# A change to a kernel

A Trainium2 kernel in Tile. Each change is traced through the code before it is run; then its result is given, and at the end why.

## The inputs

From the reference program:

~~~python
D_MODEL = 1024
BATCH = 1
SEQ = 1024
DEPTH = 1
CHUNK = 64
Q_BLOCK = 128
PLE_DIM = 256
GDN_HEADS = 4
GDN_DK = 128
GDN_DV = 128
GDN_CONV = 4
MLA_HEADS = 4
MLA_NOPE = 128
MLA_ROPE = 64
MLA_V = 128
MLA_Q_LORA = 384
MLA_KV_LORA = 256
ROPE_THETA = 10000.0
D_FF = 2816
FFN_CONV = 3
ALPHA = (2.0 * DEPTH) ** 0.25
BETA = (8.0 * DEPTH) ** -0.25
NORM_EPS = 1e-6
GDN_QK = GDN_HEADS * GDN_DK
GDN_VW = GDN_HEADS * GDN_DV
D_IN = 2 * GDN_QK + 2 * GDN_VW + 2 * GDN_HEADS + MLA_Q_LORA + MLA_KV_LORA + MLA_ROPE
D_MIX = GDN_VW + MLA_HEADS * MLA_V
kernel_name = "hybrid_gdn_mla_convffn_deepnorm"
_drawn_inputs = setup_inputs
def setup_inputs(seed: int = 0) -> dict:
    key = jax.random.key(seed)
    ks = jax.random.split(key, 24)
    f32 = jnp.float32
    L = DEPTH
    def nrm(k, shape, scale):
        return jax.random.normal(k, shape, f32) * scale
    dt = jnp.exp(jax.random.uniform(ks[5], (L, GDN_HEADS), f32, math.log(1e-3), math.log(1e-1)))
    return {
        "x": nrm(ks[0], (BATCH, SEQ, D_MODEL), 1.0),
        "p": nrm(ks[1], (L, BATCH, SEQ, PLE_DIM), 1.0),
        "w_in": nrm(ks[2], (L, D_MODEL, D_IN), D_MODEL ** -0.5),
        "gdn_conv_w": nrm(ks[3], (L, GDN_CONV, 2 * GDN_QK + GDN_VW), GDN_CONV ** -0.5),
        "gdn_a_log": jnp.log(jax.random.uniform(ks[4], (L, GDN_HEADS), f32, 1.0, 16.0)),
        "gdn_dt_bias": dt + jnp.log(-jnp.expm1(-dt)),
        "gdn_norm_g": 1.0 + nrm(ks[6], (L, GDN_DV), 0.02),
        "mla_q_norm_g": 1.0 + nrm(ks[7], (L, MLA_Q_LORA), 0.02),
        "mla_w_q_up": nrm(ks[8], (L, MLA_Q_LORA, MLA_HEADS * (MLA_NOPE + MLA_ROPE)), MLA_Q_LORA ** -0.5),
        "mla_kv_norm_g": 1.0 + nrm(ks[9], (L, MLA_KV_LORA), 0.02),
        "mla_w_kv_up": nrm(ks[10], (L, MLA_KV_LORA, MLA_HEADS * (MLA_NOPE + MLA_V)), MLA_KV_LORA ** -0.5),
        "w_out": nrm(ks[11], (L, D_MIX, D_MODEL), BETA * D_MIX ** -0.5),
        "ln1_g": 1.0 + nrm(ks[12], (L, D_MODEL), 0.02),
        "ln1_b": nrm(ks[13], (L, D_MODEL), 0.02),
        "ffn_w_up": nrm(ks[14], (L, D_MODEL, 2 * D_FF), D_MODEL ** -0.5),
        "ffn_conv_w": nrm(ks[15], (L, FFN_CONV, 2 * D_FF), FFN_CONV ** -0.5),
        "ffn_conv_b": nrm(ks[16], (L, 2 * D_FF), 0.01),
        "ffn_w_down": nrm(ks[17], (L, D_FF, D_MODEL), BETA * D_FF ** -0.5),
        "ple_w_gate": nrm(ks[18], (L, D_MODEL, D_MODEL), D_MODEL ** -0.5),
        "ple_b_gate": nrm(ks[19], (L, D_MODEL), 0.01),
        "ple_w_proj": nrm(ks[20], (L, PLE_DIM, D_MODEL), BETA * PLE_DIM ** -0.5),
        "ln2_g": 1.0 + nrm(ks[21], (L, D_MODEL), 0.02),
        "ln2_b": nrm(ks[22], (L, D_MODEL), 0.02),
    }
def setup_inputs(seed=0):
    import zlib
    import numpy as np
    out = dict(_drawn_inputs(seed))
    spreads = {}
    factors = {'gdn_a_log': 2.87,
     'gdn_norm_g': 39.16,
     'mla_q_norm_g': 8.0,
     'mla_kv_norm_g': 8.0,
     'ln1_g': 2.844,
     'ln1_b': 2.722,
     'ffn_conv_b': 8.0,
     'ple_b_gate': 200.0,
     'ln2_g': 20.707,
     'ln2_b': 21.331}
    for name, (base, spread) in spreads.items():
        noise = np.random.default_rng([zlib.crc32(name.encode()), seed]).standard_normal(out[name].shape)
        drawn = base * np.exp(spread * noise) if base else spread * noise
        out[name] = __import__('jax').numpy.asarray(drawn.astype(out[name].dtype))
    for name, factor in factors.items():
        out[name] = (out[name] * factor).astype(out[name].dtype)
    return out
~~~

## The kernel

This version passes the check below. Parts that the changes do not touch are left out, as marked.

~~~python
import heapq
from contextlib import ExitStack
import numpy as np
import concourse.bass as bass
import concourse.tile as tile
from concourse import mybir
from concourse._compat import with_exitstack
F32 = mybir.dt.float32
F32R = mybir.dt.float32r
I32 = mybir.dt.int32
AF = mybir.ActivationFunctionType
ALU = mybir.AluOpType
AX = mybir.AxisListType
P = 128
SEQ = 1024
D = 1024
NH = 4
NTB = SEQ // P
NKT = D // P
# ... lines 20 to 24 left out
O_CKV = 2440
O_KR = 2696
ALPHA = 2.0 ** 0.25
EPS = 1e-6
# ... lines 29 to 34 stand in the diff
    ident = np.eye(P, dtype=np.float32)
    utri = (i[:, None] <= i[None, :]).astype(np.float32)
    trist = (i[:, None] > i[None, :]).astype(np.float32)
    mask = np.where(i[None, :] <= i[:, None], 0.0, -BIG).astype(np.float32)
    ones = np.ones((P, P), np.float32)
    mats = np.concatenate([ident, utri, trist, ones, mask], axis=1)
    inv = (10000.0 ** (-np.arange(0, 64, 2, dtype=np.float64) / 64.0)).astype(np.float32)
    ang = np.arange(SEQ, dtype=np.float32)[None, :] * inv[:, None]
    cos = np.cos(ang.astype(np.float64)).astype(np.float32)
    sin = np.sin(ang.astype(np.float64)).astype(np.float32)
    rope = np.stack([np.tile(cos, (4, 1)), np.tile(sin, (4, 1))])
    return np.ascontiguousarray(mats), np.ascontiguousarray(rope)
@with_exitstack
def hybrid_block_kernel(
    ctx: ExitStack,
    tc: tile.TileContext,
    x, p, w_in, gdn_conv_w, gdn_a_log, gdn_dt_bias, gdn_norm_g, mla_q_norm_g, mla_w_q_up,
    mla_kv_norm_g, mla_w_kv_up, w_out, ln1_g, ln1_b, ffn_w_up, ffn_conv_w, ffn_conv_b,
    ffn_w_down, ple_w_gate, ple_b_gate, ple_w_proj, ln2_g, ln2_b, c_mats, c_rope, out,
):
    nc = tc.nc
    xf, pf, of = x[0], p[0, 0], out[0]
    cpool = ctx.enter_context(tc.tile_pool(name="cpool", bufs=1))
    sb = ctx.enter_context(tc.tile_pool(name="sb", bufs=1))
    tiny = ctx.enter_context(tc.tile_pool(name="tiny", bufs=2))
    psum = ctx.enter_context(tc.tile_pool(name="psum", bufs=2, space=bass.MemoryType.PSUM))
    BUFS = {"s": 45, "gt": 16, "gp": 10, "raw": 3, "whi": 3, "wlo": 3}
    def sbuf(tag, shape, name, dt=F32):
        return sb.tile(shape, dt, tag=tag, bufs=BUFS[tag], name=name)
    def S(name, shape=None, dt=F32):
        return sbuf("s", shape or [P, 512], name, dt)
    def SR(name, shape=None):
        return S(name, shape, F32R)
    def H(name, shape=None, dt=F32):
        return sbuf("gt", shape or [P, 512], name, dt)
    def HR(name, shape=None):
        return H(name, shape, F32R)
    def A(name):
        return psum.tile([P, 1024], F32, tag="A", name=name)
    def B(name, shape=None):
        return psum.tile(shape or [P, 512], F32, tag="B", name=name)
    def G(name, shape=None):
        return psum.tile(shape or [P, 512], F32, tag="G", name=name)
    def T(name, n, dt=F32):
        return tiny.tile([P, n], dt, tag=name, name=name, bufs=1 if n >= 32 else 2)
    def f32(ap):
        return ap.bitcast(F32)
    clock, events, order, pins = [0.0], [], [0], [True]
    def spawn(gen, delay=0.0):
        order[0] += 1
        heapq.heappush(events, (clock[0] + delay, order[0], gen))
    def hop():
        t, _, gen = heapq.heappop(events)
        clock[0] = max(clock[0], t)
        wait = next(gen, None)
        if wait is not None:
            spawn(gen, wait)
    def go():
        while events and events[0][0] <= clock[0]:
            hop()
    def until(cond):
        while not cond():
            hop()
    def finish():
        while events:
            hop()
    def pin(ins, cost=0.0):
        clock[0] += cost
        if pins[0]:
            tc.keep_in_program_order(ins)
    class Ordered:
        def __init__(self, engine):
            self.engine = engine
        def __getattr__(self, name):
            f = getattr(self.engine, name)
# ... lines 110 to 116 stand in the diff
        pin(nc.tensor.matmul(o, a, b, start=start, stop=stop), max(0.02, n * k / 2370.0))
    def tr(o, a, i):
        pin(nc.tensor.transpose(o, a, i), 0.107)
    def split(hi, lo, src, sub=None):
        act.copy(hi, src)
        (sub or dve).tensor_tensor(lo, src, f32(hi), op=ALU.subtract)
    def load_w(src, shape, name):
        raw = sbuf("raw", shape, f"{name}_raw")
        if not isinstance(src, (list, tuple)):
            src = [(raw, src)]
# ... lines 127 to 133 stand in the diff
        hi = sbuf("whi", shape, f"{name}_hi", F32R)
# ... lines 135 to 148 stand in the diff
            for w, r, n in ((w_hi, r_hi, 0), (w_lo, r_hi, 1), (w_hi, r_lo, 2)):
                for k in range(nk):
                    mm(o, w(k), r(k, i), start=n == 0 and k == 0, stop=n == 2 and k == nk - 1)
                    go()
    def rsqrt(y, v, n):
        t = T(f"rs_t{n}", n, I32)
        a = T(f"rs_a{n}", n)
        dve.tensor_single_scalar(t, v.bitcast(I32), 1, op=ALU.logical_shift_right)
        dve.tensor_scalar(y.bitcast(I32), t, -1.0, float(0x5F3759DF), op0=ALU.mult, op1=ALU.add)
        for _ in range(3):
            dve.tensor_mul(a, v, y)
# ... lines 160 to 166 stand in the diff
    dve.tensor_copy(matr[:, 1], utri)
    dve.tensor_copy(matr[:, 2], mats[:, 4])
    identr, utrir, maskr = (matr[:, i] for i in range(3))
# ... lines 170 to 176 stand in the diff
    gab = cpool.tile([P, 8], F32, name="gab")
    nc.gpsimd.dma_start(out=gab[:, 0:4], in_=gdn_dt_bias.partition_broadcast(P).rearrange("p o h -> p (o h)"))
    nc.gpsimd.dma_start(out=gab[:, 4:8], in_=gdn_a_log.partition_broadcast(P).rearrange("p o h -> p (o h)"))
    junk = cpool.tile([P, P], F32, name="junk")
# ... lines 181 to 186 left out
    jobs += [(f"ckv{f}", [(O_CKV + f * P, P)]) for f in range(2)]
    jobs += [(f"cq{f}", [(O_CQ + f * P, P)]) for f in range(3)]
    w_of = [[] for _ in jobs]
    def prepare_job(j, wait):
        name, cols = jobs[j]
        src, at = [], 0
        for c0, n in cols:
# ... lines 194 to 200 stand in the diff
        load_x(t)
# ... lines 202 to 226 stand in the diff
            for t in range(4):
                tr(ps[:, t * P:(t + 1) * P], xr[4 + t][:, k * P:(k + 1) * P], ident)
# ... lines 229 to 235 stand in the diff
        tr(pv, rows1, ident[0:54, 0:54])
        dve.tensor_copy(vec1, pv)
        yield 0
    spawn(vectors(), 10.0)
    def run_half(j, ps, hf):
        until(lambda: len(w_of[j]) == 2 and xh[-1][hf] is not None)
        hi, lo = w_of[j]
        m = hi.shape[2]
        mm3([ps[0:m, hf * 512:hf * 512 + 512]], NKT, lambda k: hi[:, k], lambda k: lo[:, k],
            lambda k, i: xh[k][hf], lambda k, i: xl[k][hf])
    def run_job(j, post):
        ps = A(jobs[j][0])
        for hf in range(2):
            if hf == 0 and j + 2 < len(jobs) and j > 0:
                spawn(prepare_job(j + 2, 4.0))
            run_half(j, ps, hf)
        for hf in range(2):
# ... lines 253 to 257 left out
    krr = [S("krr0", [64, 512]), S("krr1", [64, 512])]
    abT = [S("abT0", [8, 512]), S("abT1", [8, 512])]
    done = set()
# ... lines 261 to 266 left out
    def gates():
# ... lines 268 to 270 left out
        xa = T("xa", NTB * NH).rearrange("p (t h) -> p t h", h=NH)
        ua = T("ua", NTB * NH).rearrange("p (t h) -> p t h", h=NH)
        za = T("za", NTB * NH).rearrange("p (t h) -> p t h", h=NH)
        z2 = T("z2", NTB * NH).rearrange("p (t h) -> p t h", h=NH)
        bexp = T("bexp", NTB * NH).rearrange("p (t h) -> p t h", h=NH)
        act.activation(bexp, abp[:, :, 4:8], AF.Exp, scale=-1.0)
        dve.tensor_scalar_add(bexp, bexp, 1.0)
        dve.reciprocal(beta, bexp)
        dve.tensor_tensor(xa, abp[:, :, 0:4], gab[:, None, 0:4].broadcast_to([P, NTB, NH]), op=ALU.add)
        dve.scalar_tensor_tensor(ua, xa, -1.0, xa, op0=ALU.mult, op1=ALU.min)
        act.activation(ua, ua, AF.Exp)
        dve.tensor_scalar_add(za, ua, 2.0)
        dve.reciprocal(za, za)
        dve.tensor_mul(za, za, ua)
        dve.tensor_mul(z2, za, za)
        dve.tensor_scalar(tmp32, z2, 2.0 / 15.0, 2.0 / 13.0, op0=ALU.mult, op1=ALU.add)
        for c in (11.0, 9.0, 7.0, 5.0, 3.0, 1.0):
            dve.tensor_mul(tmp32, tmp32, z2)
# ... lines 289 to 296 stand in the diff
        yield 7.0
        cum = B("cum", [P, 3, NTB * NH])
        g_flat = g_t.rearrange("p t h -> p (t h)")
        mm(cum[:, 0], utri, g_flat, start=True, stop=True)
        mm(cum[:, 1], trist, g_flat, start=True, stop=True)
        mm(cum[:, 2], ones, g_flat, start=True, stop=True)
        act.activation(gs[:, 2:5].rearrange("p a t h -> p a (t h)"), cum, AF.Exp)
        dve.scalar_tensor_tensor(nbe, beta, -1.0, egc, op0=ALU.mult, op1=ALU.mult)
        yield 0.5
        done.add("gates")
    kd_d = tc.dram_tile([NTB, P, 512], F32, name="kd_d")
    et_d = tc.dram_tile([NTB, P, 512], F32, name="et_d")
    qv_d = tc.dram_tile([3, NH, P, SEQ], F32, name="qv_d")
    l_d = tc.dram_tile([NTB, NH, P * P], F32, name="l_d")
    tb_d = tc.dram_tile([P, 1024], F32, name="tb_d")
    ub_d = tc.dram_tile([P, 1024], F32, name="ub_d")
    def heads(ap):
        return ap.rearrange("p (h c) -> p h c", c=P)
# ... lines 315 to 321 left out
    def conv_half(f, y, ps, hf, then):
        taps = [vec1[:, (3 - i) * 12 + f:(3 - i) * 12 + f + 1] for i in range(4)]
        act.activation(y, ps[:, hf * 512:hf * 512 + 512], AF.Identity, scale=taps[0])
        yield 0.8
        for i in range(1, 4):
            lo_t = i if hf == 0 else 0
            d, s = y[:, lo_t:512], ps[:, hf * 512 + lo_t - i:hf * 512 + 512 - i]
            dve.scalar_tensor_tensor(d, s, taps[i], d, op0=ALU.mult, op1=ALU.add)
            yield 1.0
        while "decay" not in done:
            yield 0.5
        act.activation(y, y, AF.Silu)
        yield 0.7
        yield from then()
    kt = []
    for h in range(NH):
        pair = sbuf("gp", [P, 2, 512], f"kt{h}")
        kt.append([pair[:, 0], pair[:, 1]])
    flat = lambda v: v.rearrange("p t h -> p (t h)")
    def post_k(h):
        def post(hf, ps):
# ... lines 343 to 349 stand in the diff
                dve.tensor_scalar_add(kss[:, 4 * hf:4 * hf + 4, h], kq, EPS)
                yield 0.5
                done.add(f"k{h}{hf}")
            spawn(conv_half(4 + h, kt[h][hf], ps, hf, then))
        return post
    l_pairs = [sbuf("gp", [P, 2, 512], f"l{j}") for j in range(NTB // 2)]
    lms = [l_pairs[t // 2][:, t % 2] for t in range(NTB)]
    ees = {}
    def decays():
        while "gates" not in done:
            yield 0.5
        ggs = {}
        for t in range(NTB + 1):
            if t < NTB:
                ggs[t] = [HR(f"gg{t}{i}") for i in range(2)]
                for gg, g_, e in zip(ggs[t], (g_hi, g_lo), (nc.gpsimd, dve)):
                    e.tensor_tensor(heads(gg), trist.unsqueeze(1).broadcast_to([P, NH, P]), bc(f32(g_[:, t])), op=ALU.mult)
            if t > 0:
                tp = B(f"tp{t - 1}")
                mm(tp, identr, maskr.unsqueeze(1).broadcast_to([P, NH, P]), stop=False)
                for i, gg in enumerate(ggs.pop(t - 1)):
                    mm(tp, utrir, gg, start=False, stop=i == 1)
                ees[t - 1] = H(f"ee{t - 1}")
                act.activation(ees[t - 1], tp, AF.Exp)
            yield 1.6
        done.add("decay")
        for t in range(NTB):
            ep = G(f"etp{t}")
            for h in range(NH):
# ... lines 379 to 385 stand in the diff
        while not all(f"k{h}{hf}" in done for h in range(NH) for hf in range(2)):
            yield 0.5
        rsqrt(flat(br), flat(kss), NTB * NH)
        dve.tensor_mul(bk, br, br)
# ... lines 390 to 392 left out
        yield 1.5
        for t in range(NTB):
            hf, c = blk[t]
            kkp = B(f"kk_ps{t}")
            for h in range(NH):
                mm(kkp[:, hs[h]], kt[h][hf][:, c], kt[h][hf][:, c])
# ... lines 399 to 405 stand in the diff
                tr(ps[:, hs[h]], kt[h][hf][:, c], ident)
# ... lines 407 to 413 stand in the diff
    def solve():
# ... lines 415 to 421 stand in the diff
        yield 4.5
        for j in range(31):
            n, m = 31 - j, j + 1
            tv = H(f"sv_tmp{j}")[:, 0:n * m].rearrange("p (a b) -> p a b", b=m)
# ... lines 426 to 442 stand in the diff
        tw, uw = (whole[n][j // 2][:, 2 * (j % 2):2 * (j % 2) + 2] for n in ("tw", "uw"))
# ... lines 444 to 453 stand in the diff
            mm(pw[64:96, t, h], u[96:128, t, h, 64:96], uw[96:128, t, h])
        nw = H(f"nw{j}", [96, 2, NH, 32])
        for i in (0, 64):
            act.mul(nw[i:i + 32], pw[i:i + 32], -1.0)
        yield
        pu = G(f"inv_u{j}", [P, 2, NH, 64])
        for t, h in th:
            mm(pu[0:32, t, h, 0:32], tw[0:32, t, h], nw[0:32, t, h])
            mm(pu[32:64, t, h, 32:64], nw[0:32, t, h], tw[0:32, t, h])
            mm(pu[64:96, t, h, 0:32], tw[64:96, t, h], nw[64:96, t, h])
        dve.tensor_copy(u[64:96, :, :, 96:128], pu[64:96, :, :, 0:32])
        dve.tensor_copy(ti[32:64, :, :, 0:32], pu[32:64, :, :, 32:64])
        dve.tensor_copy(u[0:32, :, :, 32:64], pu[0:32, :, :, 0:32])
        nc.gpsimd.memset(u[96:128, :, :, 64:96], 0.0)
        yield
        pw2 = B(f"inv_w2{j}", [64, 2, NH, 64])
        for t, h in th:
# ... lines 471 to 478 stand in the diff
        pu2 = G(f"inv_u2{j}", [64, 2, NH, 64])
        for t, h in th:
            mm(pu2[:, t, h], ti[:, t, h], nw2[:, t, h])
        dve.tensor_copy(u[0:64, :, :, 64:128], pu2)
        yield
    def inverses():
        going = []
        for j in range(NTB // 2 + 3):
            if j < NTB // 2:
                going.append(inverse(j))
# ... lines 489 to 491 left out
            yield 3.0
        done.add("inverse")
    qv_v = qv_d.rearrange("a h p t -> a p h t")
# ... lines 495 to 508 stand in the diff
        qc, vc, et, kd = loaded[t]
        qk = B(f"qk_ps{t}")
        for h in range(NH):
            mm(qk[:, hs[h]], kt[h][hf][:, c], qc[:, hs[h]])
        dve.tensor_mul(et, qk, et)
        qp = B(f"qt_ps{t}")
        for h in range(NH):
            tr(qp[:, hs[h]], qc[:, hs[h]], ident)
        ss = T("q_ss", NH)
        sumsq(ss, qp)
        dve.tensor_scalar(rq[:, t], ss, EPS, P * EPS, op0=ALU.add, op1=ALU.mult)
    def before_v(t):
        qc, vc, et, kd = loaded.pop(t)
        vp = B(f"v_ps{t}")
        for h in range(NH):
            tr(vp[:, hs[h]], vc[:, hs[h]], ident)
        dve.tensor_tensor(heads(vc), heads(vp), bc(br[:, t]), op=ALU.mult)
        ready[t] = qc, et, vc, kd
    def old_state(t):
        (hf, c), state, r = blk[t], states[t], ready[t][2]
        if state is None:
            return
        ks = G(f"ks_ps{t}")
# ... lines 532 to 535 left out
    def new_values(t):
        qc, et, r, kd = ready.pop(t)
# ... lines 538 to 543 left out
    def new_state(t):
        qc, et, kd, vn = stepped[t]
# ... lines 546 to 557 left out
    def chunk_out(t):
        qc, et, kd, vn = stepped.pop(t)
# ... lines 560 to 566 left out
        o2 = G(f"o2_ps{t}")
        for h in range(NH):
            mm(o2[:, hs[h]], et[:, hs[h]], vn[:, hs[h]])
# ... lines 570 to 573 left out
        ms, f1, f2 = T("o_ms", NH), T("o_f1", NH), T("o_f2", NH)
        sumsq(ms, o)
        dve.scalar_tensor_tensor(f1, ms, 1.0 / P, rq[:, t], op0=ALU.mult, op1=ALU.add)
        rsqrt(f2, f1, NH)
        nc.gpsimd.tensor_tensor(heads(o), heads(o), bc(f2), op=ALU.mult)
        outs[t] = o
    def mix_out(t):
        o = outs.pop(t)
        op = B(f"oT_ps{t}")
        for h in range(NH):
# ... lines 584 to 590 stand in the diff
                if 0 <= t < NTB:
                    f(t)
        while not all(f"{n}{h}{hf}" in done for n in "vqz" for h in range(NH) for hf in range(2)) or "decay_out" not in done:
            yield 0.5
        each((load, 0), (load, 1))
        yield 3.5
        each((before_q, 0), (before_v, 0))
# ... lines 598 to 614 stand in the diff
    def post_vq(a, h, f):
# ... lines 616 to 622 stand in the diff
        return post
    def post_z(h):
# ... lines 625 to 631 stand in the diff
    def post_c(name, f):
        def post(hf, ps):
            if hf == 0:
                if f < 2:
                    whole = sbuf("gp", [P, 2, 512], f"{name}{f}")
                    raws[name, f] = [whole[:, 0], whole[:, 1]]
                else:
                    raws[name, f] = [S(f"{name}{f}_0"), S(f"{name}{f}_1")]
            c = slice(hf * 512, hf * 512 + 512)
            sq = S(f"{name}q{f}_{hf}")
            act.activation(sq, ps[:, c], AF.Square)
            act.copy(raws[name, f][hf], ps[:, c])
            if f:
                nc.gpsimd.tensor_tensor(tot[name, hf], tot[name, hf], sq, op=ALU.add)
# ... lines 646 to 648 left out
    def compress_norm(name, n, gcol, hi, lo):
# ... lines 650 to 655 left out
        for hf in range(2):
# ... lines 657 to 660 left out
        for hf in range(2):
# ... lines 662 to 670 left out
    ckh, ckl, cqh, cql = ([[None, None] for _ in range(n)] for n in (2, 2, 3, 3))
    posts = [post_rab] + [post_k(h) for h in range(NH)] + [post_vq(0, h, 8 + h) for h in range(NH)]
    posts += [post_z(h) for h in range(NH)] + [post_vq(1, h, h) for h in range(NH)]
    posts += [post_c("ckv", f) for f in range(2)] + [post_c("cq", f) for f in range(3)]
    ps0, ps1 = A("rab"), A("k0")
    for hf in range(2):
# ... lines 677 to 684 left out
        if hf == 0:
            spawn(prepare_job(3, 4.0))
            spawn(decays())
            spawn(key_products())
            spawn(scan())
    for j in range(2, len(jobs)):
        run_job(j, posts[j])
# ... lines 692 to 757 stand in the diff
                mm3([ps[:, tt]], 2, lambda k: ckh[k][t // 4][:, c], lambda k: ckl[k][t // 4][:, c],
                    lambda k, i: wh[:, k], lambda k, i: wl[:, k])
# ... lines 760 to 770 stand in the diff
            split(a, b, ps[:, hf * 512:hf * 512 + 512])
# ... lines 772 to 780 stand in the diff
        for qb in (2 * qq, 2 * qq + 1):
            nk = (qb + 1) * P
            qs = slice((qb % 4) * P, (qb % 4 + 1) * P)
            hf = qb // 4
            ps = A(f"s{h}_{qb}")
# ... lines 786 to 844 stand in the diff
        return y
    def split_wide(name, src, tag):
        raw = sbuf("raw", [P, 2, 512], f"{name}_raw")
        nc.sync.dma_start(out=raw, in_=src)
        if tag == "s":
            parts = [(SR(f"{name}h{i}"), SR(f"{name}l{i}")) for i in range(2)]
        else:
            hi, lo = sbuf(tag, [P, 2, 512], f"{name}h", F32R), sbuf(tag, [P, 2, 512], f"{name}l", F32R)
            parts = [(hi[:, i], lo[:, i]) for i in range(2)]
        for i in range(2):
            split(*parts[i], raw[:, i])
        return parts
    def layer_norm(r, g, b, final=False):
        st, mv, v, rs, nm = T("ln_st", 12), T("ln_mv", 2), T("ln_v", 1), T("ln_rs", 1), T("ln_nm", 1)
# ... lines 859 to 885 left out
    for t in range(NTB):
        hf, c = t // 4, slice((t % 4) * P, (t % 4 + 1) * P)
# ... lines 888 to 890 left out
        xr = sbuf("raw", [P, 1024], f"xres{t}")
# ... lines 892 to 901 left out
    for hf in range(2):
# ... lines 903 to 909 left out
    for hf in range(2):
# ... lines 911 to 922 left out
    for cq4 in range(4):
# ... lines 924 to 929 left out
        for t in range(NTB):
            c, hf = slice((t % 4) * P, (t % 4 + 1) * P), t // 4
            gp = B(f"gp{cq4}{t}", [P, 256])
# ... lines 933 to 960 left out
    def up_tile(f, name):
        hi, lo = split_w(w_up_v[:, :, f * P:(f + 1) * P], [P, NKT, P], name)
        ps = A(name)
# ... lines 964 to 967 left out
        for hf in range(2):
# ... lines 969 to 984 left out
    for f in range(NFT):
# ... lines 986 to 988 left out
        for hf in range(2):
# ... lines 990 to 995 left out
        src = ffn_w_down[0][f * P:(f + 1) * P, :].rearrange("p (h c) -> p h c", c=512)
# ... lines 997 to 1007 left out
def kernel(**inputs):
# ... lines 1009 to 1012 left out
    mats, rope = _constants()
    given = [(name, np.ascontiguousarray(inputs[name])) for name in _INS]
    for name, a in given + [("c_mats", mats), ("c_rope", rope)]:
        arrays[f"in_{name}_dram"] = a
        args.append(nc.dram_tensor(f"in_{name}_dram", a.shape, mybir.dt.from_np(a.dtype), kind="ExternalInput").ap())
    for i, (shape, dtype) in enumerate(_OUTS):
        dt = mybir.dt.from_np(np.dtype(dtype))
        args.append(nc.dram_tensor(f"out_{i}_dram", shape, dt, kind="ExternalOutput").ap())
# ... lines 1021 to 1025 left out
~~~

## The check

Each version is built for the chip and then run in the instruction-level simulator with its race detector on. The run must end, and the outputs must be finite and agree with the reference within bounds. A version can fail by a data race, a semaphore race, a deadlock, NaN or inf, wrong values, a read of memory that it has not written, or a refusal by the build. The simulator fills memory that was never written with NaN and refuses most reads of bytes that still belong to an earlier tile. Tile gives a tile its slot at its first write; tiles of one tag take their slots in the order in which the code first writes them, while other ready work may be reordered; a deadlock over slots is found when the kernel is built. The race detector takes semaphore waits and drains, with what follows from them, as order. Queue order serves between TensorE's matmuls and transposes, except in the row-tile case below; on another engine it does not order a compute instruction's write after an earlier compute instruction's read, whatever the distance. It also counts as data races, when nothing orders them, two engines on one PSUM bank and 32-partition quadrant, reads included; two matmuls from different row tiles of one tiling mode into one bank and quadrant; and two Pool instructions in which different Q7 cores both read or both write the same 16 partitions, the cores being counted from each operand's start partition. A wait on an engine's compute instruction covers its earlier compute instructions. Most reads of SBUF or PSUM bytes last written under another tensor's name are refused, padding included.

## Change 1, to the kernel above

~~~diff
--- before.py
+++ after.py
@@ -29,6 +29,7 @@
 BIG = 2.0 ** 100
 SCALE = 192.0 ** -0.5
 GROUP = 2
+LAG = 2
 LAST = 4
 def _constants():
     i = np.arange(P)
@@ -110,7 +111,7 @@
             def call(*a, **k):
                 pin(f(*a, **k))
             return call
-    act, dve = Ordered(nc.scalar), Ordered(nc.vector)
+    act, dve, sync = Ordered(nc.scalar), Ordered(nc.vector), Ordered(nc.sync)
     def mm(o, a, b, start=True, stop=True):
         n = int(np.prod(b.shape[1:]))
         k = 1.0 if b.dtype == F32R else 4.0
@@ -127,7 +128,7 @@
         else:
             src = [(f(raw), s) for f, s in src]
         for d, s in src:
-            nc.sync.dma_start(out=d, in_=s)
+            sync.dma_start(out=d, in_=s)
         return raw
     def split_w(src, shape, name, sub=None):
         raw = load_w(src, shape, name)
@@ -135,14 +136,14 @@
         lo = sbuf("wlo", shape, f"{name}_lo", F32R)
         split(hi, lo, raw, sub)
         return hi, lo
-    def prepare(w, src, shape, name, wait=3.0, sub=None):
+    def prepare(w, src, shape, name, wait=3.0, tags=("raw", "whi", "wlo")):
         raw = load_w(src, shape, name)
         yield wait
-        hi = sbuf("whi", shape, f"{name}_hi", F32R)
+        hi = sbuf(tags[1], shape, f"{name}_hi", F32R)
         act.copy(hi, raw)
         yield 1.1
-        lo = sbuf("wlo", shape, f"{name}_lo", F32R)
-        (sub or dve).tensor_tensor(lo, raw, f32(hi), op=ALU.subtract)
+        lo = sbuf(tags[2], shape, f"{name}_lo", F32R)
+        dve.tensor_tensor(lo, raw, f32(hi), op=ALU.subtract)
         w += [hi, lo]
     def mm3(outs, nk, w_hi, w_lo, r_hi, r_lo):
         for i, o in enumerate(outs):
@@ -160,7 +161,7 @@
             dve.scalar_tensor_tensor(a, a, -0.5, y, op0=ALU.mult, op1=ALU.mult)
             dve.scalar_tensor_tensor(y, a, 1.5, y, op0=ALU.add, op1=ALU.mult)
     mats = cpool.tile([P, 5, P], F32, name="mats")
-    nc.sync.dma_start(out=mats, in_=c_mats.rearrange("p (m c) -> p m c", c=P))
+    sync.dma_start(out=mats, in_=c_mats.rearrange("p (m c) -> p m c", c=P))
     ident, utri, trist, ones = (mats[:, i] for i in range(4))
     matr = cpool.tile([P, 3, P], F32R, name="matr")
     dve.tensor_copy(matr[:, 0], ident)
@@ -170,7 +171,7 @@
     xr = []
     def load_x(t):
         y = sbuf("gp", [P, 1024], f"xr{t}")
-        nc.sync.dma_start(out=y, in_=xf[t * P:(t + 1) * P])
+        sync.dma_start(out=y, in_=xf[t * P:(t + 1) * P])
         xr.append(y)
     for t in range(4):
         load_x(t)
@@ -194,7 +195,9 @@
             src.append((lambda raw, at=at, n=n: raw[:, :, at:at + n], w_in_v[:, :, c0:c0 + n]))
             at += n
         yield from prepare(w_of[j], src, [P, NKT, at], name, wait)
-    spawn(prepare_job(0, 3.4))
+    ea = T("ea", NH)
+    act.activation(ea, gab[:, 4:8], AF.Exp)
+    spawn(prepare_job(0, 2.5))
     spawn(prepare_job(1, 9.0))
     go()
     for t in range(4, NTB):
@@ -202,25 +205,26 @@
     spawn(prepare_job(2, 16.0))
     go()
     rows1 = S("rows1", [54, P])
-    nc.sync.dma_start(out=rows1[0:48], in_=gdn_conv_w[0].rearrange("t (f p) -> (t f) p", p=P))
-    nc.sync.dma_start(out=rows1[48:49], in_=gdn_norm_g)
-    nc.sync.dma_start(out=rows1[49:52], in_=mla_q_norm_g[0].rearrange("(f p) -> f p", p=P))
-    nc.sync.dma_start(out=rows1[52:54], in_=mla_kv_norm_g[0].rearrange("(f p) -> f p", p=P))
+    sync.dma_start(out=rows1[0:48], in_=gdn_conv_w[0].rearrange("t (f p) -> (t f) p", p=P))
+    sync.dma_start(out=rows1[48:49], in_=gdn_norm_g)
+    sync.dma_start(out=rows1[49:52], in_=mla_q_norm_g[0].rearrange("(f p) -> f p", p=P))
+    sync.dma_start(out=rows1[52:54], in_=mla_kv_norm_g[0].rearrange("(f p) -> f p", p=P))
     xh = [[None, None] for _ in range(NKT)]
     xl = [[None, None] for _ in range(NKT)]
     def split_x(hf, k, ps):
         xh[k][hf], xl[k][hf] = SR(f"xh{k}{hf}"), SR(f"xl{k}{hf}")
         split(xh[k][hf], xl[k][hf], ps)
-    pieces = [B("xT00"), G("xT01"), B("xT02"), G("xT03")]
-    for i in range(2):
-        a = A(f"xT0{4 + 2 * i}")
-        pieces += [a[:, 0:512], a[:, 512:1024]]
+    pieces = [B("xT00"), G("xT01"), B("xT02"), G("xT03"), A("xT04")[:, 0:512], A("xT05")[:, 0:512]]
     for t in range(4):
-        for k in range(NKT):
+        for k in range(6):
             tr(pieces[k][:, t * P:(t + 1) * P], xr[t][:, k * P:(k + 1) * P], ident)
     until(lambda: len(w_of[0]) == 2)
     for k in range(NKT):
-        split_x(0, k, pieces[k])
+        if k in (4, 5):
+            pieces.append((B, G)[k - 4](f"xT0{k + 2}"))
+            for t in range(4):
+                tr(pieces[k + 2][:, t * P:(t + 1) * P], xr[t][:, (k + 2) * P:(k + 3) * P], ident)
+        split_x(0, (4, 5, 0, 1, 2, 3, 6, 7)[k], pieces[(4, 5, 0, 1, 2, 3, 6, 7)[k]])
     def second_half():
         for k in range(NKT):
             ps = (B, G)[k % 2](f"xT1{k}")
@@ -229,7 +233,7 @@
             split_x(1, k, ps)
             yield 0.7
     clock[0] = 9.0
-    spawn(second_half(), 3.0)
+    spawn(second_half(), 1.0)
     vec1 = cpool.tile([P, 54], F32, name="vec1")
     def vectors():
         pv = B("pv1", [P, 54])
@@ -289,8 +293,6 @@
             dve.tensor_scalar_add(tmp32, tmp32, 2.0 / c)
         dve.tensor_mul(tmp32, tmp32, za)
         dve.scalar_tensor_tensor(tmp32, xa, 0.0, tmp32, op0=ALU.max, op1=ALU.add)
-        ea = T("ea", NH)
-        act.activation(ea, gab[:, 4:8], AF.Exp)
         dve.scalar_tensor_tensor(g_t, tmp32, -1.0, ea[:, None, :].broadcast_to([P, NTB, NH]), op0=ALU.mult, op1=ALU.mult)
         dve.tensor_copy(g_hi, g_t)
         dve.tensor_sub(g_lo, g_t, f32(g_hi))
@@ -343,7 +345,7 @@
             def then():
                 y = S(f"kq{h}{hf}")
                 act.activation(y, kt[h][hf], AF.Square)
-                yield 2.5
+                yield 4.0
                 kq = B(f"k_ss{h}{hf}", [P, 4])
                 for t in range(4):
                     mm(kq[:, t:t + 1], y[:, t * P:(t + 1) * P], ones[:, 0:1])
@@ -379,7 +381,7 @@
                 tr(ep[:, hs[h]], ees[t][:, hs[h]], ident)
             et = H(f"et{t}")
             act.copy(et, ep)
-            nc.sync.dma_start(out=et_d[t], in_=et)
+            sync.dma_start(out=et_d[t], in_=et)
             yield 2.5
         done.add("decay_out")
     def key_products():
@@ -399,7 +401,7 @@
             lm, ee = lms[t], ees[t]
             for h in range(NH):
                 dve.scalar_tensor_tensor(lm[:, hs[h]], kkp[:, hs[h]], bk[:, t, h:h + 1], ee[:, hs[h]], op0=ALU.mult, op1=ALU.mult)
-            nc.sync.dma_start(out=l_d[t].rearrange("h (p c) -> p h c", c=P), in_=heads(lm))
+            sync.dma_start(out=l_d[t].rearrange("h (p c) -> p h c", c=P), in_=heads(lm))
             yield 1.5
             ps = G(f"kt_ps{t}")
             for h in range(NH):
@@ -407,7 +409,7 @@
             kd = H(f"kd{t}")
             for h in range(NH):
                 act.mul(kd[:, hs[h]], ps[:, hs[h]], erev[:, t, h:h + 1])
-            nc.sync.dma_start(out=kd_d[t], in_=kd)
+            sync.dma_start(out=kd_d[t], in_=kd)
             yield 1.5
         spawn(solve(), 3.0)
     whole = {}
@@ -415,7 +417,7 @@
         lb = sbuf("gp", [P, 32, 32], "lb")
         lv = l_d.rearrange("t h (i r c) -> i (t h) r c", i=4, c=P)
         for i in range(4):
-            nc.sync.dma_start(out=lb[32 * i:32 * i + 32], in_=lv[i, :, :, 32 * i:32 * i + 32])
+            sync.dma_start(out=lb[32 * i:32 * i + 32], in_=lv[i, :, :, 32 * i:32 * i + 32])
         tb_ = sbuf("gp", [P, 32, 32], "tb_")
         nc.gpsimd.memset(tb_, 0.0)
         nc.gpsimd.memset(tb_.rearrange("p r s -> p (r s)")[:, 0:1024:33], 1.0)
@@ -426,17 +428,18 @@
             nc.gpsimd.tensor_tensor(tv, lb[:, m:, j:j + 1].broadcast_to([P, n, m]),
                                     tb_[:, j:j + 1, 0:m].broadcast_to([P, n, m]), op=ALU.mult)
             nc.gpsimd.tensor_tensor(tb_[:, m:, 0:m], tb_[:, m:, 0:m], tv, op=ALU.subtract)
-        nc.sync.dma_start(out=tb_d.rearrange("(b i) f -> i b f", i=4), in_=tb_.rearrange("p r s -> p (r s)"))
-        nc.gpsimd.tensor_copy(lb, tb_.rearrange("p r s -> p s r"))
-        nc.sync.dma_start(out=ub_d.rearrange("(b i) f -> i b f", i=4), in_=lb.rearrange("p r s -> p (r s)"))
+        yield 38.0
+        sync.dma_start(out=tb_d.rearrange("(b i) f -> i b f", i=4), in_=tb_.rearrange("p r s -> p (r s)"))
+        dve.tensor_copy(lb, tb_.rearrange("p r s -> p s r"))
+        sync.dma_start(out=ub_d.rearrange("(b i) f -> i b f", i=4), in_=lb.rearrange("p r s -> p (r s)"))
         for name, d in (("tw", tb_d), ("uw", ub_d)):
             v = d.rearrange("(b i) (r s) -> (i r) b s", i=4, s=32)
             whole[name] = []
             for hf in range(2):
                 y = S(f"{name}{hf}", [P, 16, 32])
-                nc.sync.dma_start(out=y, in_=v[:, 16 * hf:16 * hf + 16])
+                sync.dma_start(out=y, in_=v[:, 16 * hf:16 * hf + 16])
                 whole[name].append(y.rearrange("p (t h) s -> p t h s", h=NH))
-        yield 46.0
+        yield 7.0
         spawn(inverses())
     def inverse(j):
         u = l_pairs[j].rearrange("p t (h c) -> p t h c", c=P)
@@ -444,10 +447,10 @@
         th = [(t, h) for t in range(2) for h in range(NH)]
         ti = H(f"ti{j}", [64, 2, NH, 64])
         nc.gpsimd.memset(ti[0:32, :, :, 32:64], 0.0)
-        nc.gpsimd.tensor_copy(ti[0:32, :, :, 0:32], tw[0:32])
-        nc.gpsimd.tensor_copy(ti[32:64, :, :, 32:64], tw[32:64])
+        act.copy(ti[0:32, :, :, 0:32], tw[0:32])
+        act.copy(ti[32:64, :, :, 32:64], tw[32:64])
         for i in range(2, 4):
-            nc.gpsimd.tensor_copy(u[32 * i:32 * i + 32, :, :, 32 * i:32 * i + 32], uw[32 * i:32 * i + 32])
+            act.copy(u[32 * i:32 * i + 32, :, :, 32 * i:32 * i + 32], uw[32 * i:32 * i + 32])
         pw = B(f"inv_w{j}", [96, 2, NH, 32])
         for t, h in th:
             mm(pw[0:32, t, h], u[32:64, t, h, 0:32], uw[32:64, t, h])
@@ -471,8 +474,8 @@
             mm(pw2[:, t, h], u[64:128, t, h, 0:64], u[64:128, t, h, 64:128])
         nw2 = H(f"nw2{j}", [64, 2, NH, 64])
         act.mul(nw2, pw2, -1.0)
-        nc.gpsimd.tensor_copy(u[0:32, :, :, 0:32], uw[0:32])
-        nc.gpsimd.tensor_copy(u[32:64, :, :, 32:64], uw[32:64])
+        act.copy(u[0:32, :, :, 0:32], uw[0:32])
+        act.copy(u[32:64, :, :, 32:64], uw[32:64])
         nc.gpsimd.memset(u[32:64, :, :, 0:32], 0.0)
         nc.gpsimd.memset(u[64:128, :, :, 0:64], 0.0)
         yield
@@ -495,14 +498,14 @@
     mix_d = tc.dram_tile([4, P, 4, 512], F32, name="mix_d")
     def load_chunk(name, a, t):
         y = H(f"{name}{t}")
-        nc.sync.dma_start(out=heads(y), in_=qv_v[a, :, :, t * P:(t + 1) * P])
+        sync.dma_start(out=heads(y), in_=qv_v[a, :, :, t * P:(t + 1) * P])
         return y
     loaded, ready, outs, stepped = {}, {}, {}, {}
     states = [None]
     def load(t):
         et, kd = H(f"etc{t}"), H(f"kdc{t}")
-        nc.sync.dma_start(out=et, in_=et_d[t])
-        nc.sync.dma_start(out=kd, in_=kd_d[t])
+        sync.dma_start(out=et, in_=et_d[t])
+        sync.dma_start(out=kd, in_=kd_d[t])
         loaded[t] = load_chunk("qc", 1, t), load_chunk("vc", 0, t), et, kd
     def before_q(t):
         hf, c = blk[t]
@@ -584,7 +587,7 @@
             tr(op[:, hs[h]], o[:, hs[h]], ident)
         zc = load_chunk("zc", 2, t)
         dve.scalar_tensor_tensor(zc, op, vec1[:, 48:49], zc, op0=ALU.mult, op1=ALU.mult)
-        nc.sync.dma_start(out=mix_d[t // 4, :, :, (t % 4) * P:(t % 4 + 1) * P], in_=heads(zc))
+        sync.dma_start(out=mix_d[t // 4, :, :, (t % 4) * P:(t % 4 + 1) * P], in_=heads(zc))
     def scan():
         def each(*steps):
             for f, t in steps:
@@ -598,17 +601,18 @@
         yield 1.5
         while "inverse" not in done:
             yield 0.5
-        for t in range(NTB + 1):
-            each((old_state, t), (before_q, t + 1))
+        for t in range(NTB):
+            each((old_state, t))
             yield 2.2
-            each((new_values, t), (before_v, t + 1))
+            each((new_values, t))
             if outs:
                 mix_out(min(outs))
             yield 1.8
-            each((new_state, t), (load, t + 2))
+            each((new_state, t), (before_q, t + 1))
             yield 0.9
-            each((chunk_out, t - 1))
-            yield 0.9
+            each((chunk_out, t), (before_v, t + 1), (load, t + 2))
+            yield 1.2
+        yield 3.0
         while outs:
             mix_out(min(outs))
             yield 2.0
@@ -616,7 +620,7 @@
         def post(hf, ps):
             y = S(f"{'vq'[a]}{h}_{hf}")
             def then():
-                nc.sync.dma_start(out=qv_d[a, h, :, hf * 512:hf * 512 + 512], in_=y)
+                sync.dma_start(out=qv_d[a, h, :, hf * 512:hf * 512 + 512], in_=y)
                 yield 1.0
                 done.add(f"{'vq'[a]}{h}{hf}")
             spawn(conv_half(f, y, ps, hf, then))
@@ -625,7 +629,7 @@
         def post(hf, ps):
             y = S(f"z{h}_{hf}")
             act.activation(y, ps[:, hf * 512:hf * 512 + 512], AF.Silu)
-            nc.sync.dma_start(out=qv_d[2, h, :, hf * 512:hf * 512 + 512], in_=y)
+            sync.dma_start(out=qv_d[2, h, :, hf * 512:hf * 512 + 512], in_=y)
             done.add(f"z{h}{hf}")
         return post
     raws, tot = {}, {}
@@ -692,66 +696,82 @@
         if j == 18:
             spawn(compress_norm("ckv", 2, 52, ckh, ckl), 2.5)
     spawn(compress_norm("cq", 3, 49, cqh, cql), 2.5)
-    finish()
-    pins[0] = False
-    cos, sin = [], []
-    for hf in range(2):
-        for lst, i in ((cos, 0), (sin, 1)):
-            y = S(f"rope{i}{hf}")
-            nc.sync.dma_start(out=y, in_=c_rope[i, :, hf * 512:hf * 512 + 512])
-            lst.append(y)
-    k_hh, k_ll = [], []
-    for hf in range(2):
-        c1, c2 = S(f"kc{hf}", [64, 512]), S(f"ks{hf}", [64, 512])
-        y = krr[hf]
-        nc.vector.tensor_mul(c1, y, cos[hf][0:64])
-        nc.vector.tensor_mul(c2[0:32], y[32:64], sin[hf][32:64])
-        nc.vector.tensor_mul(c2[32:64], y[0:32], sin[hf][0:32])
-        nc.vector.tensor_sub(c1[0:32], c1[0:32], c2[0:32])
-        nc.vector.tensor_add(c1[32:64], c1[32:64], c2[32:64])
-        hh, ll = SR(f"k_hh{hf}"), SR(f"k_ll{hf}", [64, 512])
-        split(hh[0:64], ll, c1)
-        nc.sync.dma_start(out=f32(hh[64:128]), in_=f32(hh[0:64]))
-        k_hh.append(hh)
-        k_ll.append(ll)
     wq_v = mla_w_q_up[0].rearrange("(k p) (h c) -> p k h c", p=P, c=192)
-    rps = []
-    for i in range(2):
-        hi, lo = split_w([(lambda raw, k=k: raw[:, k].rearrange("p (h c) -> p h c", c=32), wq_v[:, k, :, 128 + 32 * i:160 + 32 * i]) for k in range(3)],
-                         [P, 3, P], f"wqr{i}", nc.gpsimd)
-        ps = A(f"qr{i}")
-        mm3([ps[:, 0:512], ps[:, 512:1024]], 3, lambda k: hi[:, k], lambda k: lo[:, k],
-            lambda k, i_: cqh[k][i_], lambda k, i_: cql[k][i_])
-        rps.append(ps)
-    q_rot = [[None, None] for _ in range(NH)]
-    for hf in range(2):
-        c = slice(hf * 512, hf * 512 + 512)
-        m = [S(f"qm{i}{hf}") for i in range(4)]
-        nc.vector.tensor_mul(m[0], rps[0][:, c], cos[hf])
-        nc.vector.tensor_mul(m[1], rps[1][:, c], sin[hf])
-        nc.vector.tensor_mul(m[2], rps[0][:, c], sin[hf])
-        nc.vector.tensor_mul(m[3], rps[1][:, c], cos[hf])
-        nc.vector.tensor_sub(m[0], m[0], m[1])
-        nc.vector.tensor_add(m[2], m[2], m[3])
-        for h in range(NH):
-            q_rot[h][hf] = SR(f"q_rot{h}_{hf}")
-        for i in range(2):
-            hi, lo = SR(f"qrh{i}{hf}"), SR(f"qrl{i}{hf}")
-            split(hi, lo, m[2 * i], nc.gpsimd)
-            for h in range(NH):
-                nc.sync.dma_start(out=f32(q_rot[h][hf][32 * i:32 * i + 32]), in_=f32(hi[32 * h:32 * h + 32]))
-                nc.sync.dma_start(out=f32(q_rot[h][hf][64 + 32 * i:96 + 32 * i]), in_=f32(lo[32 * h:32 * h + 32]))
     wkv_v = mla_w_kv_up[0].rearrange("(k p) (h c) -> p k h c", p=P, c=256)
     mm_d = tc.dram_tile([NH, P, 2, 512], F32, name="mm_d")
     values, keys, queries = {}, {}, {}
+    cos, sin, k_hh, k_ll = [], [], [], []
+    q_rot = [[None, None] for _ in range(NH)]
+    def rotate_keys():
+        for hf in range(2):
+            for lst, i in ((cos, 0), (sin, 1)):
+                y = S(f"rope{i}{hf}")
+                sync.dma_start(out=y, in_=c_rope[i, :, hf * 512:hf * 512 + 512])
+                lst.append(y)
+        yield 4.0
+        k_hhs, k_lls = sbuf("gp", [P, 2, 512], "k_hh", F32R), sbuf("gp", [64, 2, 512], "k_ll", F32R)
+        for hf in range(2):
+            c1, c2 = S(f"kc{hf}", [64, 512]), S(f"ks{hf}", [64, 512])
+            y = krr[hf]
+            nc.gpsimd.tensor_tensor(c1, y, cos[hf][0:64], op=ALU.mult)
+            nc.gpsimd.tensor_tensor(c2[0:32], y[32:64], sin[hf][32:64], op=ALU.mult)
+            nc.gpsimd.tensor_tensor(c2[32:64], y[0:32], sin[hf][0:32], op=ALU.mult)
+            nc.gpsimd.tensor_tensor(c1[0:32], c1[0:32], c2[0:32], op=ALU.subtract)
+            nc.gpsimd.tensor_tensor(c1[32:64], c1[32:64], c2[32:64], op=ALU.add)
+            yield 8.0
+            hh, ll = k_hhs[:, hf], k_lls[:, hf]
+            split(hh[0:64], ll, c1, nc.gpsimd)
+            sync.dma_start(out=f32(hh[64:128]), in_=f32(hh[0:64]))
+            k_hh.append(hh)
+            k_ll.append(ll)
+    def query_parts(i):
+        ps = up_ps(f"qr{i}", 3, cqh, cql)
+        y = [S(f"qr{i}{hf}") for hf in range(2)]
+        for hf in range(2):
+            act.copy(y[hf], ps[:, hf * 512:hf * 512 + 512])
+        return y
+    def rotate_queries(r):
+        for hf in range(2):
+            a, b, m, n = r[0][hf], r[1][hf], S(f"qm0{hf}"), S(f"qm1{hf}")
+            dve.tensor_mul(m, a, cos[hf])
+            dve.tensor_mul(n, b, sin[hf])
+            dve.tensor_sub(m, m, n)
+            yield 2.0
+            nc.gpsimd.tensor_tensor(a, a, sin[hf], op=ALU.mult)
+            nc.gpsimd.tensor_tensor(b, b, cos[hf], op=ALU.mult)
+            nc.gpsimd.tensor_tensor(a, a, b, op=ALU.add)
+            yield 3.0
+            for h in range(NH):
+                q_rot[h][hf] = SR(f"q_rot{h}_{hf}")
+            for i in range(2):
+                hi, lo = SR(f"qrh{i}{hf}"), SR(f"qrl{i}{hf}")
+                split(hi, lo, (m, a)[i], nc.gpsimd)
+                for h in range(NH):
+                    sync.dma_start(out=f32(q_rot[h][hf][32 * i:32 * i + 32]), in_=f32(hi[32 * h:32 * h + 32]))
+                    sync.dma_start(out=f32(q_rot[h][hf][64 + 32 * i:96 + 32 * i]), in_=f32(lo[32 * h:32 * h + 32]))
+                yield 1.0
+        done.add("q_rot")
+    def src_v(h):
+        return [(lambda raw, k=k: raw[:, k].rearrange("p (h c) -> p h c", c=P), wkv_v[:, k, h:h + 2, 128:256]) for k in range(2)], [P, 2, 256]
+    def src_kn(h):
+        return wkv_v[:, :, h, 0:128], [P, 2, P]
+    def src_qn(h):
+        return wq_v[:, :, h, 0:128], [P, 3, P]
+    def src_qr(i):
+        return [(lambda raw, k=k: raw[:, k].rearrange("p (h c) -> p h c", c=32), wq_v[:, k, :, 128 + 32 * i:160 + 32 * i]) for k in range(3)], [P, 3, P]
+    up_w = {}
+    def prepare_up(name, what, i):
+        up_w[name] = []
+        src, shape = what(i)
+        spawn(prepare(up_w[name], src, shape, f"w{name}", 3.0, tags=("raw", "gt", "gt")))
+    def ready_w(name):
+        until(lambda: len(up_w[name]) == 2)
+        return up_w.pop(name)
     def value_pair(h):
-        wh, wl = split_w([(lambda raw, k=k: raw[:, k].rearrange("p (h c) -> p h c", c=P), wkv_v[:, k, h:h + 2, 128:256]) for k in range(2)],
-                         [P, 2, 256], f"wv{h}", nc.gpsimd)
+        wh, wl = ready_w(f"v{h}")
         values[h // 2] = []
         for t2 in range(NTB // 2):
-            if t2 % 2 == 0:
-                pa = A(f"v_{h}_{t2}").rearrange("p (a b c) -> p a b c", b=2, c=256)
-            ps = pa[:, t2 % 2]
+            ps = (B, G)[t2 % 2](f"v_{h}_{t2}", [P, 2, 256])
             for tt in range(2):
                 t = 2 * t2 + tt
                 c = slice((t % 4) * P, (t % 4 + 1) * P)
@@ -760,11 +780,14 @@
             v = sbuf("gp", [P, 2, 2, 256], f"v{h}_{t2}", F32R)
             split(v[:, 0], v[:, 1], ps)
             values[h // 2].append(v)
-    def up(name, src, nk, chi, clo):
-        hi, lo = split_w(src, [P, nk, P], f"w{name}", nc.gpsimd)
+    def up_ps(name, nk, chi, clo):
+        hi, lo = ready_w(name)
         ps = A(name)
         mm3([ps[:, 0:512], ps[:, 512:1024]], nk, lambda k: hi[:, k], lambda k: lo[:, k],
             lambda k, i: chi[k][i], lambda k, i: clo[k][i])
+        return ps
+    def up(name, nk, chi, clo):
+        ps = up_ps(name, nk, chi, clo)
         oh, ol = [], []
         for hf in range(2):
             a, b = SR(f"{name}h{hf}"), SR(f"{name}l{hf}")
@@ -772,9 +795,34 @@
             oh.append(a)
             ol.append(b)
         return oh, ol
-    def head_in(h):
-        keys[h] = up(f"kn{h}", wkv_v[:, :, h, 0:128], 2, ckh, ckl)
-        queries[h] = up(f"qn{h}", wq_v[:, :, h, 0:128], 3, cqh, cql)
+    prepare_up("v0", src_v, 0)
+    prepare_up("kn0", src_kn, 0)
+    spawn(rotate_keys())
+    until(lambda: "ckv" in done)
+    value_pair(0)
+    prepare_up("qr0", src_qr, 0)
+    keys[0] = up("kn0", 2, ckh, ckl)
+    prepare_up("qr1", src_qr, 1)
+    until(lambda: "cq" in done)
+    rps = [query_parts(0)]
+    prepare_up("qn0", src_qn, 0)
+    rps.append(query_parts(1))
+    spawn(rotate_queries(rps), 0.5)
+    queries[0] = up("qn0", 3, cqh, cql)
+    def softmax(h, qb, ps, y):
+        nk = (qb + 1) * P
+        dve.memset(ps[0:64, nk - 64:nk], -3.0e38)
+        mx = T("mx", 1)
+        dve.tensor_reduce(mx, ps[:, 0:nk], axis=AX.X, op=ALU.max)
+        dve.tensor_scalar_mul(mx, mx, -SCALE)
+        yield 0.3 + 0.0011 * nk
+        sm, rinv = T("sm", 1), T("rinv", 1)
+        act.activation(y[:, 0:nk], ps[:, 0:nk], AF.Exp, bias=mx, scale=SCALE, accum_out=sm)
+        yield 0.4 + 0.0009 * nk
+        dve.reciprocal(rinv, sm)
+        dve.tensor_scalar_mul(y[:, 0:nk], y[:, 0:nk], rinv)
+        yield 0.3 + 0.0011 * nk
+        done.add(f"p{h}{qb}")
     def scores(h, qq):
         (knh, knl), (qnh, qnl) = keys[h], queries[h]
         prob = []
@@ -786,59 +834,69 @@
             for b in range((nk + 511) // 512):
                 n = max(256, min(512, nk - 512 * b))
                 o_ = ps[:, b * 512:b * 512 + n]
-                mm(o_, qnh[hf][:, qs], knh[b][:, 0:n], start=True, stop=False)
+                mm(o_, qnh[hf][:, qs], knh[b][:, 0:n], stop=False)
                 mm(o_, qnh[hf][:, qs], knl[b][:, 0:n], start=False, stop=False)
                 mm(o_, qnl[hf][:, qs], knh[b][:, 0:n], start=False, stop=False)
                 mm(o_, q_rot[h][hf][:, qs], k_hh[b][:, 0:n], start=False, stop=False)
-                mm(o_, q_rot[h][hf][0:64, qs], k_ll[b][:, 0:n], start=False, stop=True)
-            nc.vector.memset(ps[0:64, nk - 64:nk], -3.0e38)
-            mx = T("mx", 1)
-            nc.vector.tensor_reduce(mx, ps[:, 0:nk], axis=AX.X, op=ALU.max)
-            nc.vector.tensor_scalar_mul(mx, mx, -SCALE)
-            sm, rinv = T("sm", 1), T("rinv", 1)
-            y = sbuf("gp", [P, 1024], f"p{h}_{qb}")
-            nc.scalar.activation(y[:, 0:nk], ps[:, 0:nk], AF.Exp, bias=mx, scale=SCALE, accum_out=sm)
-            nc.vector.reciprocal(rinv, sm)
-            nc.vector.tensor_scalar_mul(y[:, 0:nk], y[:, 0:nk], rinv)
+                mm(o_, q_rot[h][hf][0:64, qs], k_ll[b][:, 0:n], start=False)
+                go()
+            y = sbuf(("whi", "wlo")[qb % 2], [P, 1024], f"p{h}_{qb}")
+            spawn(softmax(h, qb, ps, y), 0.1)
             prob.append(y)
         return prob
     def attend(h, qq, prob):
+        vs = slice((h % 2) * P, (h % 2 + 1) * P)
+        v = values[h // 2]
+        ov = B(f"ov{h}_{qq}", [P, 256])
+        until(lambda: f"p{h}{2 * qq + 1}" in done)
         pts = []
-        for j2 in range(qq + 1):
-            pt = G(f"pt{h}_{qq}_{j2}", [P, 2, 256])
-            for jj in range(2):
-                j = 2 * j2 + jj
-                for qi in range(2):
-                    d = pt[:, jj, qi * P:(qi + 1) * P]
-                    if j > 2 * qq + qi:
-                        nc.vector.memset(d, 0.0)
-                    else:
-                        tr(d, prob[qi][:, j * P:(j + 1) * P], ident)
-            a, b = HR(f"pth{h}_{qq}_{j2}", [P, 2, 256]), HR(f"ptl{h}_{qq}_{j2}", [P, 2, 256])
-            split(a, b, pt)
-            pts.append((a, b))
-        v = values[h // 2]
-        vs = slice((h % 2) * P, (h % 2 + 1) * P)
-        ov = B(f"ov{h}_{qq}", [P, 256])
-        mm3([ov], 2 * qq + 2, lambda j: v[j // 2][:, 0, j % 2, vs], lambda j: v[j // 2][:, 1, j % 2, vs],
-            lambda j, i: pts[j // 2][0][:, j % 2], lambda j, i: pts[j // 2][1][:, j % 2])
+        for j2 in range(qq + 1 + LAG):
+            if j2 <= qq:
+                pt = (G, B, G)[j2 % 3](f"pt{h}_{qq}_{j2}", [P, 2, 256])
+                for jj in range(2):
+                    j = 2 * j2 + jj
+                    for qi in range(2):
+                        d = pt[:, jj, qi * P:(qi + 1) * P]
+                        if j > 2 * qq + qi:
+                            dve.memset(d, 0.0)
+                        else:
+                            tr(d, prob[qi][:, j * P:(j + 1) * P], ident)
+                a, b = HR(f"pth{h}_{qq}_{j2}", [P, 2, 256]), HR(f"ptl{h}_{qq}_{j2}", [P, 2, 256])
+                split(a, b, pt)
+                pts.append((a, b))
+            if j2 >= LAG:
+                i = j2 - LAG
+                for jj in range(2):
+                    for n, (w, r) in enumerate(((0, 0), (1, 0), (0, 1))):
+                        mm(ov, v[i][:, w, jj, vs], pts[i][r][:, jj], start=i == jj == n == 0, stop=i == qq and jj == 1 and n == 2)
+            go()
         y = H(f"ovs{h}_{qq}", [P, 256])
-        nc.scalar.copy(y, ov)
-        nc.sync.dma_start(out=mm_d[h, :, qq // 2, (qq % 2) * 256:(qq % 2) * 256 + 256], in_=y)
-    value_pair(0)
-    head_in(0)
+        act.copy(y, ov)
+        sync.dma_start(out=mm_d[h, :, qq // 2, (qq % 2) * 256:(qq % 2) * 256 + 256], in_=y)
     todo = None
     for h in range(NH):
         for qq in range(NTB // 2):
+            if h == 0 and qq == 0:
+                until(lambda: len(k_ll) == 2 and "q_rot" in done)
             prob = scores(h, qq)
+            if qq == 0 and h < NH - 1:
+                if h % 2 == 1:
+                    prepare_up(f"v{h + 1}", src_v, h + 1)
+                prepare_up(f"kn{h + 1}", src_kn, h + 1)
+            if qq == 1 and h < NH - 1:
+                prepare_up(f"qn{h + 1}", src_qn, h + 1)
             if todo is not None:
                 attend(*todo)
             todo = (h, qq, prob)
             if qq == 1 and h < NH - 1:
                 if h % 2 == 1:
                     value_pair(h + 1)
-                head_in(h + 1)
+                keys[h + 1] = up(f"kn{h + 1}", 2, ckh, ckl)
+            if qq == 2 and h < NH - 1:
+                queries[h + 1] = up(f"qn{h + 1}", 3, cqh, cql)
     attend(*todo)
+    finish()
+    pins[0] = False
     def broadcast_row(name, src, tag):
         y = sbuf(tag, [P, 2, 512], name)
         nc.sync.dma_start(out=y, in_=src.rearrange("o (h c) -> o h c", c=512).partition_broadcast(P).rearrange("p o h c -> p (o h) c"))
~~~

### Trace

1. The diff, in order.
- `LAG = 2`; `sync = Ordered(nc.sync)`: most DMAs are now kept in program order on SP.
- `prepare` takes `tags`; the hi and lo weights may go to `gt`.
- `ea` is computed before the first weight job.
- xT pieces: B, G, B, G, A, A first, then B and G for pieces 6 and 7; the split order is 4,5,0,1,2,3,6,7.
- `solve`: the waits move, and the `lb` copy goes from Pool to `dve`. `inverse`: six Pool copies become `act.copy`.
- `scan`: the steps are reordered over `range(NTB)`.
- `finish()` moves to the end, so the MLA part now runs beside the generators.
- `rotate_keys` runs on Pool, with `k_hh` and `k_ll` in `gp`; `rotate_queries` is split between DVE and Pool.
- The up weights go through `prepare_up`, and value PSUM goes to B/G.
- `softmax` is a generator, with its output in `whi`/`wlo`; `attend` lags its products by two.

2. `ea`. `gab` is loaded by the two `nc.gpsimd.dma_start` calls, which stand earlier than the new `act.activation(ea, gab[:, 4:8], AF.Exp)`. The tag `ea` has one tile, and its later reader in `gates` is the same name. This closes.

3. xT pieces. Each PSUM tag has two slots: B and G take one bank each, A takes two, 2+2+4 = 8 banks. Trips 0 to 3 split pieces 4, 5, 0, 1. Trip 4 opens `B("xT06")`; the older B tile, xT00, was split at trip 2. Trip 5 opens `G("xT07")`; xT01 was split at trip 3. The transposes write `pieces[6]` and `pieces[7]` from columns `(k + 2) * P`, that is 768 and 896, and trips 6 and 7 split them. All eight `xh[k][0]` are set before `run_half`. No fault.

4. Inverse. `act.copy(u[32 * i:...], uw[...])` is SBUF to SBUF with equal start partitions. The remaining Pool memsets include `u[96:128, :, :, 64:96]` and `u[64:128, :, :, 0:64]`, which put different cores on partitions 96 to 127. The `pw2` matmuls read `u[64:128, t, h, 0:64]` and `u[64:128, t, h, 64:128]`, so PE waits for the first memset, and the second memset waits for PE. They are ordered.

5. Attention slots. In `attend`, at most three (hi, lo) pairs are live in `gt`, 6 tiles, since `i = j2 - LAG` consumes the pair of two trips before. Up weights add at most 6 and `ovs` adds 1: 13 of 16. `ov` holds one B slot, and `pt` rotates G, B, G, each freed by its split. The probabilities take one `whi` and one `wlo` per `scores` call, with two calls alive: 2 of 3 each.

6. Does `softmax` finish before `attend` reads? `until(lambda: f"p{h}{2 * qq + 1}" in done)` covers the odd block; the even one was spawned earlier with a shorter `nk`. A third `A("s...")` waits for the exp on ACT, which does not wait on that matmul, so this is no cycle. The transposes read `j <= 2 * qq + qi`, inside the written `y[:, 0:nk]`. For `qq = 0` the trips are j2 = 0, 1, 2; only trip 2 multiplies, with start at the first product and stop at `i == qq and jj == 1 and n == 2`. It closes.

7. `gp` while the scan may still run. There are 10 slots. `kt` holds 4 up to `old_state(7)`, the `l` pairs hold up to 4, the `cq` raws 2, and `v0_*` needs 4, `k_hh`/`k_ll` 2. Job halves cost 24 × 512/2370 = 5.2, so jobs 18 to 21 cost about 41 of clock; a scan trip yields 6.1. `value_pair(0)` therefore falls near scan trip 6 or 7, where about kt 4 + l3 1 + cq 2 leave three slots for four v tiles. If the fourth `act.copy` comes before the `cq` norm in ACT order, a cycle is possible. The deciding lines of `compress_norm` and of the scan steps are left out, so this stays a possible deadlock, not a shown one.

8. `rotate_keys`, new on Pool. Legality: all operands are in SBUF, and those of the five rotation instructions are fp32. `krr[hf]` is `[64, 512]`, and `cos`/`sin` are loaded whole by `sync.dma_start` before use. The operands' sources are written under their own names.

9. Does anything order these Pool instructions against each other? The first two are
`nc.gpsimd.tensor_tensor(c1, y, cos[hf][0:64], op=ALU.mult)` and
`nc.gpsimd.tensor_tensor(c2[0:32], y[32:64], sin[hf][32:64], op=ALU.mult)`.
The first reads `y` from start partition 0: cores 0, 1, 2, 3 read partitions 0-15, 16-31, 32-47, 48-63. The second reads `y` from start partition 32: cores 0 and 1 read 32-47 and 48-63. So partitions 32-47 of `y` are read by core 2 in one and by core 0 in the other, and 48-63 by cores 3 and 1. The check counts that as a data race when unordered, reads included.

10. Looking for an order. The first instruction writes `c1`, the second writes `c2`; they share only the input `y`, so there is no read-after-write, write-after-read or write-after-write between them and no dependency that gives a semaphore wait. The waits of the second are for the `sin` DMA and for the slot of `ks{hf}`; neither depends on the first. The slot could belong to some earlier tile, but `c1` is still alive, so its own release is not waited on. The Trainium skill's GPSIMD page says consecutive Pool instructions are not a barrier between Q7 cores, and that a core starts its next instruction as soon as it finishes its own share, so adjacency on the queue does not help. No `yield`, and no instruction of another engine, stands between the two lines; `yield` would not be a wait in any case.

11. The rest of the block. The third instruction reads `y[0:32]` with cores 0 and 1, as the first does, so it adds no conflict on the input. It writes `c2[32:64]`, whose bytes the second does not write. The fourth and fifth use `c1` and `c2` results and so do depend on the earlier ones, but they come after the pair and cannot order it. The second trip, `hf = 1`, repeats the pattern on `krr[1]`. The removed lines had the same slices on `nc.vector`, where there are no Q7 cores, so the hazard arrives with the move.

12. `rotate_queries` on Pool uses whole 128-partition operands, so each core keeps its own 16 partitions; the writes back into `a` follow the DVE read `dve.tensor_mul(m, a, cos[hf])` by a tile dependency. The `q_rot` DMAs fill rows 0-31, 64-95 and then 32-63, 96-127, all 128 before `"q_rot"` is added. No fault.

13. Weighing. The read pair on `y` in `rotate_keys` is unordered on every schedule, in both halves. The `gp` count could stop the build earlier, but that rests on left-out lines and a close timing sum. The forecast is a data race between two Pool instructions whose different cores read the same partitions of `krr`.

Verdict before the run: it fails with a data race (chance of passing: 12 in 100).

### Result

The version passed the check.

## Why change 1 passed

A near version deadlocked:

~~~text
DeadlockException: Deadlock detected!
Tile qn0_3672 (needed by I-3673, InstMatmult from kernel.py::118) is waiting for a slot of tag 'A' of pool 'psum' (bufs=2); all of that tag's slots are held by qr0_3612, qr1_3647.
If the tiles on a line above must be live at the same time, raise bufs= for their tag or give some of them another tag.
  line 1075, in kernel: with tile.TileContext(nc) as tc:
~~~

From that version to this one:

~~~diff
--- before.py
+++ after.py
@@ -725,22 +725,26 @@
             k_hh.append(hh)
             k_ll.append(ll)
-    def rotate_queries(rps):
+    def query_parts(i):
+        ps = up_ps(f"qr{i}", 3, cqh, cql)
+        y = [S(f"qr{i}{hf}") for hf in range(2)]
         for hf in range(2):
-            c = slice(hf * 512, hf * 512 + 512)
-            m = [S(f"qm{i}{hf}") for i in range(4)]
-            dve.tensor_mul(m[0], rps[0][:, c], cos[hf])
-            dve.tensor_mul(m[1], rps[1][:, c], sin[hf])
-            yield 1.4
-            dve.tensor_mul(m[2], rps[0][:, c], sin[hf])
-            dve.tensor_mul(m[3], rps[1][:, c], cos[hf])
-            yield 1.4
-            dve.tensor_sub(m[0], m[0], m[1])
-            dve.tensor_add(m[2], m[2], m[3])
-            yield 1.4
+            act.copy(y[hf], ps[:, hf * 512:hf * 512 + 512])
+        return y
+    def rotate_queries(r):
+        for hf in range(2):
+            a, b, m, n = r[0][hf], r[1][hf], S(f"qm0{hf}"), S(f"qm1{hf}")
+            dve.tensor_mul(m, a, cos[hf])
+            dve.tensor_mul(n, b, sin[hf])
+            dve.tensor_sub(m, m, n)
+            yield 2.0
+            nc.gpsimd.tensor_tensor(a, a, sin[hf], op=ALU.mult)
+            nc.gpsimd.tensor_tensor(b, b, cos[hf], op=ALU.mult)
+            nc.gpsimd.tensor_tensor(a, a, b, op=ALU.add)
+            yield 3.0
             for h in range(NH):
                 q_rot[h][hf] = SR(f"q_rot{h}_{hf}")
             for i in range(2):
                 hi, lo = SR(f"qrh{i}{hf}"), SR(f"qrl{i}{hf}")
-                split(hi, lo, m[2 * i], nc.gpsimd)
+                split(hi, lo, (m, a)[i], nc.gpsimd)
                 for h in range(NH):
                     sync.dma_start(out=f32(q_rot[h][hf][32 * i:32 * i + 32]), in_=f32(hi[32 * h:32 * h + 32]))
@@ -801,7 +805,7 @@
     prepare_up("qr1", src_qr, 1)
     until(lambda: "cq" in done)
-    rps = [up_ps("qr0", 3, cqh, cql)]
+    rps = [query_parts(0)]
     prepare_up("qn0", src_qn, 0)
-    rps.append(up_ps("qr1", 3, cqh, cql))
+    rps.append(query_parts(1))
     spawn(rotate_queries(rps), 0.5)
     queries[0] = up("qn0", 3, cqh, cql)
~~~

The near version broke at tag `A`, with `bufs=2`. `query_parts(0)` and `query_parts(1)` fill both slots with `qr0` and `qr1`, and `up("qn0", 3, cqh, cql)` then asks for a third.

The line that keeps this right is `act.copy(y[hf], ps[:, hf * 512:hf * 512 + 512])`. It is written before the first `qn0` matmul and is the last read of each `ps`. `rotate_queries` then works only on SBUF tiles.

In the near version, `dve.tensor_mul(m[0], rps[0][:, c], cos[hf])` and its companions read PSUM from a generator spawned with delay 0.5, and the second half came after several yields. Its message says that `qn0_3672`, needed by I-3673, waits while `qr0_3612` and `qr1_3647` hold both slots.

The message does not name the rest of the cycle. Likely a pinned DVE instruction ahead of those reads waits on a matmul pinned behind I-3673.

The rule of slots and program order comes from the code and the check's text; the two held slots come from the message.

The Pool pair in `rotate_keys` was not reported as a race. No printed line shows what orders it. Likely the builder, which generates all semaphores, adds the wait.

The trace in hindsight. Step 10 went wrong. It said of the reads `y` and `y[32:64]` that there is "no dependency that gives a semaphore wait". Its count of cores in step 9 stands, and the hazard is real on trn2. It assumed that the builder adds a wait only where one access of a pair is a write, though no printed line writes a semaphore and the waits are left to the builder. That silence should have left the race possible, where step 13 called it unordered "on every schedule".

No step visited the `A` slots of `qr0`, `qr1` and `qn0`. Step 6 looked at `A` only for scores. The `return psum.tile([P, 1024], F32, tag="A", name=name)` line, with `bufs=2` in the pool, showed the risk, and `act.copy(y[hf], ...)` showed its answer.

Step 5's 13 of 16 omits the scan's `gt` tiles (`etc`, `kdc`, `qc`, `vc` among them), which can still be live when the first up weights are prepared. Step 7's possible `gp` deadlock has its lines in the passing version, and the build found no cycle.

To carry over. When pinned work is overlapped and a PSUM tag has two slots, check that the last read of a held tile is written before the first matmul that needs a third slot, or does not wait on that matmul or on work pinned behind it. Two Pool reads counted from different start partitions, in which different Q7 cores read the same 16 partitions, are a hazard to check for an ordering wait, but the absence of an explicit semaphore in such a kernel does not prove that none is generated.
